# A change to a kernel

A Trainium2 kernel in Tile for eight cores. Each change is traced through the code before it is run; then its result is given, and at the end why.

## The inputs

From the reference program:

~~~python
D_MODEL = 1024
BATCH = 1
SEQ = 256
DEPTH = 1
DEC_BATCH = 1
DEC_SEQ = 1024
PAST_LEN = 128
GRID_W = 64
GLA_HEADS = 4
GLA_DK = 128
GLA_DV = 256
GLA_RANK = 16
GLA_GATE_NORM = 16.0
GLA_CHUNK = 64
GLA_QK = GLA_HEADS * GLA_DK
GLA_V = GLA_HEADS * GLA_DV
ATT_HEADS = 8
ATT_KV_HEADS = 2
ATT_HD = 128
ATT_Q = ATT_HEADS * ATT_HD
ATT_KV = ATT_KV_HEADS * ATT_HD
ROPE_THETA = 10000.0
Q_BLOCK = 128
N_EXPERTS = 16
CAPACITY_FACTOR = 2
EXPERT_FF = 2048
EPS = 1e-6
IN_SPLITS = (GLA_QK, GLA_QK, GLA_V, GLA_V, GLA_RANK, GLA_RANK, ATT_Q, ATT_KV, ATT_KV, D_MODEL, D_MODEL)
D_IN = GLA_QK * 2 + GLA_V * 2 + GLA_RANK * 2 + ATT_Q + ATT_KV * 2 + D_MODEL * 2
kernel_name = 'hybrid_gla_gqa_ec_encoder'
_drawn_inputs = setup_float32
def setup_float32(seed: int = 0) -> dict:
    key = jax.random.key(0)
    ks = jax.random.split(key, 24)
    L = DEPTH
    def nrm(k, shape, scale):
        return jax.random.normal(k, shape, jnp.float32) * scale
    return {
        'x_prompt': nrm(ks[0], (BATCH, SEQ, D_MODEL), 1.0),
        'x_sample': nrm(ks[1], (DEC_BATCH, DEC_SEQ, D_MODEL), 1.0),
        'norm_mix': 1.0 + nrm(ks[2], (L, D_MODEL), 0.02),
        'w_in': nrm(ks[3], (L, D_MODEL, D_IN), D_MODEL ** -0.5),
        'w_gk_f': nrm(ks[4], (L, GLA_RANK, GLA_QK), GLA_RANK ** -0.5),
        'b_gk_f': nrm(ks[5], (L, GLA_QK), 0.1),
        'w_gk_b': nrm(ks[6], (L, GLA_RANK, GLA_QK), GLA_RANK ** -0.5),
        'b_gk_b': nrm(ks[7], (L, GLA_QK), 0.1),
        'gla_norm': 1.0 + nrm(ks[8], (L, GLA_DV), 0.02),
        'q_norm': 1.0 + nrm(ks[9], (L, ATT_HD), 0.02),
        'k_norm': 1.0 + nrm(ks[10], (L, ATT_HD), 0.02),
        'w_o_gla': nrm(ks[11], (L, GLA_V, D_MODEL), GLA_V ** -0.5),
        'w_o_att': nrm(ks[12], (L, ATT_Q, D_MODEL), ATT_Q ** -0.5),
        'w_out': nrm(ks[13], (L, D_MODEL, D_MODEL), D_MODEL ** -0.5),
        'norm_ffn': 1.0 + nrm(ks[14], (L, D_MODEL), 0.02),
        'w_router': nrm(ks[15], (L, D_MODEL, N_EXPERTS), D_MODEL ** -0.5),
        'w_e_gate': nrm(ks[16], (L, N_EXPERTS, D_MODEL, EXPERT_FF), D_MODEL ** -0.5),
        'w_e_up': nrm(ks[17], (L, N_EXPERTS, D_MODEL, EXPERT_FF), D_MODEL ** -0.5),
        'w_e_down': nrm(ks[18], (L, N_EXPERTS, EXPERT_FF, D_MODEL), EXPERT_FF ** -0.5),
    }
def setup_float32(seed=0):
    import zlib
    import numpy as np
    out = dict(_drawn_inputs(seed))
    spreads = {}
    factors = {'norm_mix': 3.031,
     'b_gk_f': 3.864,
     'b_gk_b': 3.975,
     'gla_norm': 5.108,
     'q_norm': 8.0,
     'k_norm': 8.0,
     'norm_ffn': 3.506}
    for name, (base, spread) in spreads.items():
        noise = np.random.default_rng([zlib.crc32(name.encode()), seed]).standard_normal(out[name].shape)
        drawn = base * np.exp(spread * noise) if base else spread * noise
        out[name] = __import__('jax').numpy.asarray(drawn.astype(out[name].dtype))
    for name, factor in factors.items():
        out[name] = (out[name] * factor).astype(out[name].dtype)
    return out
def setup_inputs():
    return {k: jnp.asarray(v).astype(jnp.bfloat16) for k, v in setup_float32(0).items()}
~~~

## The kernel

This version passes the check below. Parts that the changes do not touch are left out, as marked.

~~~python
from contextlib import ExitStack
import numpy as np
import concourse.bass as bass
from concourse import mybir
F32 = mybir.dt.float32
F16 = mybir.dt.float16
BF16 = mybir.dt.bfloat16
I16 = mybir.dt.int16
ALU = mybir.AluOpType
ACT = mybir.ActivationFunctionType
AX = mybir.AxisListType
G8 = [list(range(8))]
EPS = 1e-6
NT = 10
NCMP = 5
T = 1280
GQ, GK, GV, GG, RF, AQ, AK, AV, ZA = 0, 512, 1024, 2048, 3072, 3104, 4128, 4384, 4640
def input_shard_spec():
    e = ("core_a", "core_b", "hbm")
    return {
        "w_e_gate": (None, e, None, None),
        "w_e_up": (None, e, None, None),
        "w_e_down": (None, e, None, None),
    }
def _tables():
    t = np.arange(1024)
    inv = 10000.0 ** (-np.arange(0, 64, 2, dtype=np.float32) / np.float32(64))
    ang = np.concatenate([(t // 64)[:, None] * inv, (t % 64)[:, None] * inv], axis=-1).astype(np.float32)
    sgn = np.stack([-np.sin(ang), np.sin(ang)], -1).reshape(1024, 128)
    cs = np.stack([np.repeat(np.cos(ang), 2, axis=-1), sgn], 1).reshape(8, 128, 2, 128).transpose(1, 0, 2, 3)
    j = np.arange(128)[:, None]
    i = np.arange(128)[None, :]
    same = (j // 64) == (i // 64)
    masks = np.stack([(same & (i >= j)), (same & (i <= j)), (j < i)], 1).astype(np.int16)
    return np.ascontiguousarray(cs.astype(np.float16)), np.ascontiguousarray(masks)
def kernel(tc, ins, outs):
    nc = tc.nc
    V, S, PE, PL, SY = nc.vector, nc.scalar, nc.tensor, nc.gpsimd, nc.sync
    es = ExitStack()
    pid = nc.partition_id()
    kvr = pid // 4
    gr = pid % 4
    cs_np, masks_np = _tables()
    cs_d = nc.inline_tensor(cs_np, name="rope_tab")
    masks_d = nc.inline_tensor(masks_np, name="mask_tab")
    id16_d = nc.inline_tensor(np.eye(128, dtype=np.float16), name="id16_tab")
    id32_d = nc.inline_tensor(np.eye(128, dtype=np.float32), name="id32_tab")
    iota_d = nc.inline_tensor(np.tile(np.arange(128, dtype=np.float16)[None], (128, 1)), name="iota_tab")
    cm_np = np.ones((128, T), np.float16)
    cm_np[:, 0::64] = 0
    cm_d = nc.inline_tensor(cm_np, name="chunk_tab")
    p_ = np.arange(128)[:, None]
    r_ = np.arange(8)[None, :]
    sidx = (r_ % 4) * 256 + 2 * p_ + r_ // 4
    pidx = (r_ % 4) * 64 + (r_ // 4) * 32 + p_ % 32
    key_np = np.stack([f(i) for i in (sidx, pidx) for f in (lambda i: 1.0 - i * 2.0 ** -23, lambda i: (2048 - i) * 2.0 ** -120)], 2).astype(np.float32)
    key_d = nc.inline_tensor(key_np, name="key_tab")
    sh_np = np.zeros((32, 224), np.float32)
    sh_np[np.arange(32), 96 + np.arange(32)] = 1.0
    sh_d = nc.inline_tensor(sh_np, name="shift_tab")
    cp = es.enter_context(tc.sbuf_pool(name="persist", bufs=1))
    wp = es.enter_context(tc.sbuf_pool(name="stream", bufs=6))
    id16 = cp.tile([128, 128], F16, name="id16")
    id32 = cp.tile([128, 128], F32, name="id32")
    iota = cp.tile([128, 128], F16, name="iota")
    masks = cp.tile([128, 3, 128], I16, name="masks")
    ones_bf = cp.tile([128, 128], BF16, name="ones_bf")
    S.preload_act_table_set("natural_log_exp_and_others")
    epst = cp.tile([128, 1], F32, name="epst")
    ones16 = cp.tile([128, 1], F16, name="ones16")
    nm = cp.tile([128, 8], BF16, name="nm")
    nff = cp.tile([128, 8], BF16, name="nff")
    gn = cp.tile([128, 2], BF16, name="gn")
    gn32 = cp.tile([128, 2], F32, name="gn32")
    bgk = cp.tile([128, 2], BF16, name="bgk")
    nbgk = cp.tile([128, 2], F32, name="nbgk")
    mbgk = cp.tile([128, 2], F32, name="mbgk")
    qkn = cp.tile([128, 256], BF16, name="qkn")
    wrt = cp.tile([128, 8, 16], BF16, name="wrt")
    wrs = cp.tile([128, 8, 16], F16, name="wrs")
    xo = cp.tile([128, 1024], BF16, name="xo")
    xop = cp.tile([32, 1024], BF16, name="xop")
    battn = cp.tile([128, 8, 160], F16, name="battn")
    x1T = cp.tile([128, 8, 160], F16, name="x1T")
    h2 = cp.tile([128, 1024], F16, name="h2")
    h2p = cp.tile([32, 1024], F16, name="h2p")
    shz = cp.tile([32, 224], F32, name="shz")
    ones32 = cp.tile([32, 128], F32, name="ones32")
    half16 = cp.tile([128, 1], F16, name="half16")
    zero18 = cp.tile([128, 18], F16, name="zero18")
    crank = cp.tile([128, 8], F32, name="crank")
    kc = cp.tile([128, 4], F32, name="kc")
    affa = cp.tile([128, 2, 16], F32, name="affa")
    asend = cp.tile([128, 8, 4], F32, name="asend")
    arecv = cp.tile([128, 8, 4], F32, name="arecv")
    aff, affp = affa[:, 0, :], affa[:32, 1, :]
    PL.memset(epst[:], EPS)
    PL.memset(ones_bf[:], 1.0)
    SY.dma_start(out=id16[:], in_=id16_d[:, :])
    ea = ExitStack()
    ap2 = ea.enter_context(tc.sbuf_pool(name="a2", bufs=1))
    ep1 = ExitStack()
    ap1 = ep1.enter_context(tc.sbuf_pool(name="a1", bufs=1))
    ps = ea.enter_context(tc.psum_pool(name="psa", bufs=2))
    def after(later, first):
        tc.add_manual_dep(later.ins, first.ins.name, mybir.DependencyInfo(mybir.DependencyClass.NoSync, mybir.DependencyReason.DATA), reason="queue order")
    def rsqrt(o, a, n, np_):
        i = S.activation(out=o, in_=a, func=ACT.Ln, scale=1.0 / n, bias=epst[:np_, :])
        S.activation(out=o, in_=o, func=ACT.Exp, scale=-0.5)
        return i
    def mmt(shape, dt=F32, name="mm"):
        return ps.tile(shape, dt, tag="mm", bufs=2, name=name)
    def tpt(shape, dt=F16, name="tp"):
        return ps.tile(shape, dt, tag="tp", bufs=2, name=name)
    def bgt(shape, dt=F32, name="bg"):
        return ps.tile(shape, dt, tag="bg", bufs=2, name=name)
    xs, xp = ins["x_sample"], ins["x_prompt"]
    win = ins["w_in"][0].rearrange("(k p) c -> p k c", p=128)
    w1 = ap1.tile([128, 8, 512], BF16, name="w1")
    w2 = ap1.tile([128, 8, 256], BF16, name="w2")
    wr_ = ap1.tile([128, 8, 32], BF16, name="wr_")
    csA = ap1.tile([128, 2, 2, 128], F16, name="csA")
    csB = ap1.tile([128, 6, 2, 128], F16, name="csB")
    cmk = ap2.tile([128, 512], F16, name="cmk")
    wgk = ap2.tile([32, 2, 128], BF16, name="wgk")
    hh = (pid // 2) * 128
    hTs = ap1.tile([128, 8, 8, 128], F16, name="hTs")
    hTp = ap1.tile([128, 8, 8, 32], F16, name="hTp")
    hms = ap1.tile([128, 8, 128], F16, name="hms")
    hmp = ap1.tile([128, 8, 32], F16, name="hmp")
    rown = ap1.tile([32, 160], F16, name="rown")
    rall = ap2.tile([32, 8, 160], F16, name="rall")
    hoT = ap2.tile([128, 8, 160], F16, name="hoT")
    xc = ap1.tile([128, 1024], BF16, name="xc")
    xcp = ap1.tile([32, 1024], BF16, name="xcp")
    TO = [8, 9, 0, 1, 2, 3, 4, 5, 6, 7]
    def load_w1(i):
        off = (AQ + pid * 128, AK + kvr * 128, AV + kvr * 128, GV + pid * 128)[i]
        SY.dma_start(out=w1[:, :, i * 128:(i + 1) * 128], in_=win[:, :, bass.ds(off, 128)])
    SY.dma_start(out=xcp[:], in_=xp[0, bass.ds(pid * 32, 32), :])
    SY.dma_start(out=xc[:], in_=xs[0, bass.ds(pid * 128, 128), :])
    S.dma_start(out=nm[:], in_=ins["norm_mix"][0].rearrange("(k p) -> p k", p=128))
    SY.dma_start(out=wr_[:], in_=win[:, :, RF:RF + 32])
    for i in range(4):
        load_w1(i)
    SY.dma_start(out=csA[:], in_=cs_d[:, 0:2])
    qk_b = lambda n: ins[n][0:1, :].broadcast_to([128, 128])
    PL.dma_start(out=qkn[:, 0:128], in_=qk_b("q_norm"))
    PL.dma_start(out=qkn[:, 128:256], in_=qk_b("k_norm"))
    PL.memset(wgk[:], 0.0)
    for key, x_ap, np_, dst in (("p", xcp, 32, hmp), ("s", xc, 128, hms)):
        junk = ap1.tile([128, 1024], BF16, tag="junk", bufs=1, name="junk")
        st = ap1.tile([128, 2], F32, tag="st", bufs=2, name="st")
        S.activation(out=junk[:np_], in_=x_ap[:], func=ACT.Square, accum_out=st[:np_, 0:1])
        rsqrt(st[:np_, 1:2], st[:np_, 0:1], 1024, np_)
        h = ap1.tile([128, 1024], F16, tag="h", bufs=2, name="h")
        V.tensor_scalar(out=h[:np_], in0=x_ap[:], scalar1=st[:np_, 1:2], scalar2=None, op0=ALU.mult)
        tp = tpt([128, 8, 128])
        for k in range(8):
            PE.transpose(tp[:, k, :np_], h[:np_, k * 128:(k + 1) * 128], id16[:np_, :np_])
        V.tensor_tensor(out=dst[:], in0=tp[:, :, :np_], in1=nm[:].unsqueeze(2).broadcast_to([128, 8, np_]), op=ALU.mult)
    pr = mmt([128, 512])
    for k in range(8):
        PE.matmul(pr[:32, 0:128], lhsT=wr_[:, k, :], rhs=hms[:, k, :], start=(k == 0), stop=(k == 7))
    for k in range(8):
        PE.matmul(pr[:32, 128:160], lhsT=wr_[:, k, :], rhs=hmp[:, k, :], start=(k == 0), stop=(k == 7))
    S.activation(out=rown[:], in_=pr[:32, 0:160], func=ACT.Copy, scale=-1.0)
    with tc.collective(replica_groups=G8, shared_outs=[hTp[:], hTs[:], rall[:]], sems=3) as cc:
        incp = cc.remote_dma_broadcast_einops(hTp[:].rearrange("p r k t -> p r (k t)"), hmp[:].rearrange("p k t -> p (k t)"), remote_sem=cc.sems[0], repeat="R p f -> S p R f")
        incs = cc.remote_dma_broadcast_einops(hTs[:].rearrange("p r k t -> p r (k t)"), hms[:].rearrange("p k t -> p (k t)"), remote_sem=cc.sems[1], repeat="R p f -> S p R f")
        cc.wait_inc(cc.sems[0], incp, acquire=[hTp[:]])
        incr = cc.remote_dma_broadcast_einops(rall[:], rown[:], remote_sem=cc.sems[2], repeat="R p f -> S p R f")
        cc.wait_inc(cc.sems[1], incs, acquire=[hTs[:]])
        cc.wait_inc(cc.sems[2], incr, acquire=[rall[:]])
    hTq = ap1.tile([128, 2, 8, 128], F16, name="hTq")
    qv = lambda u: (hTq[:, u].rearrange("p k (r t) -> p r k t", r=4), hTp[:, u * 4:u * 4 + 4])
    V.tensor_copy(out=qv(0)[0], in_=qv(0)[1])
    S.activation(out=qv(1)[0], in_=qv(1)[1], func=ACT.Copy)
    queue = [None]
    def late(out, in_):
        d = SY.dma_start(out=out, in_=in_)
        if queue[0] is not None:
            after(d, queue[0])
        queue[0] = d
# ... lines 185 to 189 left out
    late(masks[:], masks_d[:, :, :])
    PL.dma_start(out=wgk[0:16, 0, :], in_=ins["w_gk_f"][0][:, bass.ds(hh, 128)])
    PL.dma_start(out=wgk[16:32, 1, :], in_=ins["w_gk_b"][0][:, bass.ds(hh, 128)])
    PL.dma_start(out=bgk[:, 0:1], in_=ins["b_gk_f"][0, bass.ds(hh, 128)].rearrange("(p o) -> p o", o=1))
    PL.dma_start(out=bgk[:, 1:2], in_=ins["b_gk_b"][0, bass.ds(hh, 128)].rearrange("(p o) -> p o", o=1))
    PL.memset(ones16[:], 1.0)
    PL.memset(half16[:], 0.5)
    PL.memset(ones32[:], 1.0)
    PL.memset(zero18[:], 0.0)
    PL.memset(crank[:, 0:NCMP], 64.0 * (8 - NCMP))
    PL.memset(crank[:, NCMP:8], 64.0 * (8 - NCMP) - 0.5)
    def stream(src):
        w = wp.tile([128, 8, 512], BF16, tag="w8", name="w8")
        late(w[:], src)
        return w
# ... lines 205 to 211 left out
    late(iota[:], iota_d[:, :])
    late(kc[:], key_d[:, bass.ds(pid, 1), :].rearrange("p a b -> p (a b)"))
    late(shz[:], sh_d[:, :])
    kview = lambda n: ins[n][0].rearrange("(k p) c -> p k c", p=128)
# ... lines 216 to 218 left out
    rsq = ap2.tile([128, 10], F32, name="rsq")
    vv = ap2.tile([128, 10, 256], F16, name="vv")
    qkT = ap2.tile([128, 2, T], F16, name="qkT")
    qT, kT = qkT[:, 0, :], qkT[:, 1, :]
    gqT = ap2.tile([128, T], F16, name="gqT")
    gkT = ap2.tile([128, T], F16, name="gkT")
# ... lines 225 to 227 left out
    def pA(t):
        p = pst[t] = mmt([128, 512])
        for k in range(8):
            PE.matmul(p[:], lhsT=hTs[:, t, k, :] if t < 8 else hTq[:, t - 8, k, :], rhs=w1[:, k, :], start=(k == 0), stop=(k == 7))
    def pB(t):
        p = pst[t]
        G = ap1.tile([128, 256], F16, tag="G32", bufs=2, name="G32")
        jk = ap1.tile([128, 256], BF16, tag="jk", bufs=1, name="jk")
        st = ap1.tile([128, 4], F32, tag="st4", bufs=3, name="st4")
        S.activation(out=jk[:, 0:128], in_=p[:, 0:128], func=ACT.Square, accum_out=st[:, 0:1])
        S.activation(out=jk[:, 128:256], in_=p[:, 128:256], func=ACT.Square, accum_out=st[:, 1:2])
        rsqrt(st[:, 2:4], st[:, 0:2], 128, 128)
        S.activation(out=vv[:, t, :], in_=p[:, 256:512], func=ACT.Copy)
# ... lines 241 to 245 left out
        A = ap1.tile([128, 2, 128], F16, tag="ropeA", bufs=2, name="ropeA")
        B = ap1.tile([128, 2, 128], F16, tag="ropeB", bufs=2, name="ropeB")
        Y = ap1.tile([128, 2, 128], F16, tag="ropeY", bufs=2, name="ropeY")
        g3_ = G[:].rearrange("p (a i) -> p a i", a=2)
        sw = G[:].rearrange("p (a i w) -> p a i w", a=2, w=2)[:, :, :, ::-1]
        PL.tensor_tensor(out=B[:].rearrange("p a (i w) -> p a i w", w=2), in0=sw, in1=tab[:, 1, :].rearrange("p (i w) -> p i w", w=2).unsqueeze(1).broadcast_to([128, 2, 64, 2]), op=ALU.mult)
        V.tensor_tensor(out=A[:], in0=g3_, in1=tab[:, 0, :].unsqueeze(1).broadcast_to([128, 2, 128]), op=ALU.mult)
        lastv[0] = V.tensor_tensor(out=Y[:], in0=A[:], in1=B[:], op=ALU.add)
        ropeY[t] = Y
    def rope_T(t):
        tp = tpt([128, 2, 128])
        for a in range(2):
            PE.transpose(tp[:, a, :], ropeY[t][:, a, :], id16[:])
        S.activation(out=qkT[:, :, t * 128:(t + 1) * 128], in_=tp[:], func=ACT.Copy)
    def proj_cols(c0, n):
        pb = bgt([128, 2, 512])
        for u, (wt, dst, sc) in enumerate(((w2[:, :, 128:256], gkT, 1.0), (w2[:, :, 0:128], gqT, 128.0 ** -0.5))):
            for k in range(8):
                rhs = hTs[:, c0 // 128:c0 // 128 + 4, k, :] if c0 < 1024 else hTp[:, :, k, :]
                PE.matmul(pb[:, u, :n].rearrange("p (a b) -> p a b", b=rhs.shape[-1]), lhsT=wt[:, k, :], rhs=rhs, start=(k == 0), stop=(k == 7))
            S.activation(out=dst[:, c0:c0 + n], in_=pb[:, u, :n], func=ACT.Copy, scale=sc)
    qs = [ap2.tile([128, T], F16, tag="q16", bufs=2, name="q16") for _ in range(2)]
    khT = [ap2.tile([128, 10, 128], F16, tag="khm", bufs=2, name="khm") for _ in range(2)]
    Pm = [ap2.tile([128, 10, 128], F16, tag="Pm", bufs=2, name="Pm") for _ in range(2)]
    kh = [ap2.tile([128, 20], F32, tag="dT", bufs=2, name="dT") for _ in range(2)]
    for d in range(2):
        PL.memset(Pm[d][:], 0.0)
    gst = {}
    def gtmp(tag, dt=F32):
        return ap2.tile([128, 512], dt, tag=tag, bufs=1, name=tag)
    segs = [(0, 512), (512, 512), (1024, 256)]
    def g1(s_):
        c0, n = segs[s_]
        pb = bgt([128, 2, 512])
        for d in range(2):
            rhs = rall[:, s_ * 4:s_ * 4 + 4, 0:128] if s_ < 2 else rall[:, :, 128:160]
            PE.matmul(pb[:, d, :n].rearrange("p (a b) -> p a b", b=rhs.shape[-1]), lhsT=wgk[:, d, :], rhs=rhs, start=True, stop=True)
        for d in range(2):
# ... lines 284 to 288 left out
            S.activation(out=u[:, :n], in_=u[:, :n], func=ACT.Ln, bias=1.0)
            gst[s_, d] = [u, sp_]
    def g2(s_, d):
        c0, n = segs[s_]
        u, sp_ = gst[s_, d]
        V.tensor_tensor(out=sp_[:, :n], in0=sp_[:, :n], in1=u[:, :n], op=ALU.max)
        b = u
# ... lines 296 to 301 left out
        S.activation(out=n_[:, :n], in_=b[:, :n], func=ACT.Exp, scale=1.0 / 16)
        S.activation(out=e[:, :n], in_=b[:, :n], func=ACT.Exp, scale=-1.0 / 16)
        gst[s_, d] = [e, n_]
    def g3(s_, d):
        c0, n = segs[s_]
        e, n_ = gst[s_, d]
        nb = n // 64
        dT = kh[d][:, c0 // 64:c0 // 64 + nb]
        V.tensor_tensor(out=n_[:, :n], in0=n_[:, :n], in1=gkT[:, c0:c0 + n], op=ALU.mult)
        V.tensor_copy(out=dT, in_=e[:, :n].rearrange("p (c i) -> p c i", i=64)[:, :, 63 if d == 0 else 0])
        V.tensor_tensor(out=e[:, :n], in0=e[:, :n], in1=gqT[:, c0:c0 + n], op=ALU.mult)
        PL.tensor_copy(out=qs[d][:, c0:c0 + n], in_=e[:, :n])
        kh_ = gtmp("g_k%d" % d, F16)
        V.tensor_tensor(out=kh_[:, :n].rearrange("p (c i) -> p c i", i=64), in0=n_[:, :n].rearrange("p (c i) -> p c i", i=64),
                        in1=dT.unsqueeze(2).broadcast_to([128, nb, 64]), op=ALU.mult)
        gst[s_, d] = [e, n_, kh_]
    def g4(s_):
        c0, n = segs[s_]
        t0, nt = c0 // 128, n // 128
        pb = bgt([128, 2, 4, 128])
        for d in range(2):
            e, n_, kh_ = gst[s_, d]
            for t in range(nt):
                cs_ = slice(t * 128, (t + 1) * 128)
# ... lines 326 to 331 left out
    ET = mybir.EngineType
    ms = ExitStack()
    otp = ap2.tile([128, 2, 128], F16, name="otp")
    agp = ap2.tile([128, 8 * 256 + 256], F16, name="agp")
    ast = {}
    def a1_pe(n):
        sample = n < 8
        kb, c0 = (8, 0) if sample else (2, 1024)
        nk = kb * 128
        sp = bgt([128, 1024])
        for c in range(0, nk, 512):
            w = min(512, nk - c)
            PE.matmul(sp[:, c:c + w], lhsT=qT[:, n * 128:(n + 1) * 128], rhs=kT[:, c0 + c:c0 + c + w], start=True, stop=True)
        st = ap2.tile([128, 4], F32, tag="ast", bufs=3, name="ast")
        Pt = ap2.tile([128, 1024], F16, tag="Pt", bufs=2, name="Pt")
        ast[n] = [kb, c0, nk, st, Pt, sp]
    def a1_dve(n):
        kb, c0, nk, st, Pt, sp = ast[n]
        V.reduce_max(out=st[:, 0:1], in_=sp[:, :nk], axis=AX.X)
        V.scalar_tensor_tensor(out=st[:, 1:2], in0=st[:, 0:1], scalar=-1.0, in1=rsq[:, n:n + 1], op0=ALU.mult, op1=ALU.mult)
    def a1_act(n):
        kb, c0, nk, st, Pt, sp = ast[n]
        S.activation(out=Pt[:, :nk], in_=sp[:, :nk], func=ACT.Exp, bias=st[:, 1:2], scale=rsq[:, n:n + 1], accum_out=st[:, 2:3])
    def a2_dve(n):
        kb, c0, nk, st, Pt, sp = ast[n]
        V.reciprocal(out=st[:, 3:4], in_=st[:, 2:3])
        D = ap2.tile([128, 128], F16, tag="rdiag", bufs=2, name="rdiag")
        V.tensor_scalar(out=D[:], in0=id16[:], scalar1=st[:, 3:4], scalar2=None, op0=ALU.mult)
        ast[n].append(D)
    def a2_pe(n):
        kb, Pt, D = ast[n][0], ast[n][4], ast[n][6]
        PT = ap2.tile([128, 8, 128], F16, tag="PT", bufs=2, name="PT")
        for k0 in range(0, kb, 4):
            kn = min(4, kb - k0)
            tp = tpt([128, 4, 128], F32)
            for k in range(k0, k0 + kn):
                PE.matmul(tp[:, k - k0, :], lhsT=Pt[:, k * 128:(k + 1) * 128], rhs=D[:], start=True, stop=True)
            S.activation(out=PT[:, k0:k0 + kn, :], in_=tp[:, :kn, :], func=ACT.Copy)
        ast[n] += [None, PT]
    def a2_act(n):
        pass
    def a3_pe(n):
        kb, c0, PT = ast[n][0], ast[n][1], ast[n][8]
        o = mmt([128, 512])
        for k in range(kb):
            PE.matmul(o[:, :128], lhsT=vv[:, c0 // 128 + k, 0:128], rhs=PT[:, k, :], start=(k == 0), stop=(k == kb - 1))
        ast[n].append(o)
    def a3_dve(n):
        S.activation(out=battn[:, n, 0:128] if n < 8 else otp[:, n - 8, :], in_=ast[n][9][:, :128], func=ACT.Copy)
    S16 = [ap2.tile([128, 20, 128], F16, tag="S16", bufs=2, name="S16") for _ in range(2)]
# ... lines 382 to 384 left out
    def su(d, q, g0):
        seq = order[d][q]
        if g0 == 0:
            has_state[d][seq[0]] = False
            prev[d] = None
        grp = seq[g0:min(g0 + 8, len(seq) - 1)]
        up = bgt([128, 2, 4, 128])
        slot, cnt = {}, [0, 0]
# ... lines 393 to 397 left out
        for u, c in enumerate(grp):
            nxt, sl = seq[g0 + u + 1], slot[c]
            st = ap2.tile([128, 128], F32, tag="st%d" % d, bufs=2, name="stt")
            if prev[d] is None:
                V.tensor_copy(out=st[:], in_=sl)
            else:
                V.scalar_tensor_tensor(out=st[:], in0=prev[d][:], scalar=kh[d][:, c:c + 1], in1=sl, op0=ALU.mult, op1=ALU.add)
            PL.tensor_copy(out=S16[d][:, nxt, :], in_=st[:])
            prev[d] = st
    def go(ts):
        for t in ts:
# ... lines 409 to 411 left out
            todo = [(d, c) for c in (2 * t, 2 * t + 1) for d in range(2) if has_state[d][c]]
            for i, (d, c) in enumerate(todo):
                hf = c % 2
                PE.matmul(p[:, hf * 64:(hf + 1) * 64], lhsT=S16[d][:, c, :], rhs=qs[d][:, c * 64:(c + 1) * 64], start=False, stop=(i == len(todo) - 1))
            dv = osend[:].rearrange("p (v g) t -> p v g t", v=2)
            if t < 8:
# ... lines 418 to 421 left out
    def xchg_o():
        with tc.collective(replica_groups=G8, shared_outs=[orecv[:]], sems=1) as cc:
            inc = cc.remote_dma_broadcast_einops(orecv[:], osend[:], remote_sem=cc.sems[0], rearrange="R p S f -> S p R f")
            cc.wait_inc(cc.sems[0], inc, acquire=[orecv[:]])
    def xchg_p():
        with tc.collective(replica_groups=G8, shared_outs=[agp[:]], sems=1) as cc:
            inc = cc.remote_dma_broadcast_einops(agp[:, 0:2048].rearrange("p (r f) -> p r f", r=8), otp[:].rearrange("p a b -> p (a b)"),
                                                 remote_sem=cc.sems[0], repeat="R p f -> S p R f")
            cc.wait_inc(cc.sems[0], inc, acquire=[agp[:]])
    def unpack_p():
        for kv in range(2):
            sv = agp[:, bass.ds(gr * 256 + kvr * 64 + kv * 1024, 256)].rearrange("p (n i w) -> p n i w", n=2, w=2)
            dv = battn[:].rearrange("p (w v n) t -> p w v n t", w=2, v=2)
            for w in range(2):
                V.tensor_copy(out=dv[:, w, kv, :, 128:160], in_=sv[:, :, 0:32, w])
    def zg(g):
# ... lines 438 to 446 left out
        e = ap3.tile([128, 9, 160], F32, tag="sge", bufs=1, name="sge")[:, :b - a, :]
        S.activation(out=e, in_=zraw[:, a:b, :], func=ACT.Exp, scale=-1.0)
        S.activation(out=e, in_=e, func=ACT.Ln, bias=1.0)
        S.activation(out=sig[:, a:b, :], in_=e, func=ACT.Exp, scale=-1.0)
    def both(f, *a):
        f(*a, 0)
        f(*a, 1)
    for i, t in enumerate(TO):
        if i == 2:
            proj_cols(*segs[2])
# ... lines 457 to 508 left out
    osend = ap3.tile([128, 8, 160], F16, name="osend")
    sig = ap3.tile([128, 24, 160], F16, name="sig")
    zs = sig[:, 8:24, :]
    gs = ap3.tile([128, 8, 160], F16, name="gs")
    zraw = ap3.tile([128, 24, 160], F16, name="zraw")
    orecv = ap3.tile([128, 8, 160], F16, name="orecv")
    xoT = ap3.tile([128, 8, 160], F16, name="xoT")
    after(V.tensor_copy(out=gn32[:], in_=gn[:]), lastv[0])
    wrsop = V.tensor_tensor(out=wrs[:], in0=wrt[:], in1=nff[:].unsqueeze(2).broadcast_to([128, 8, 16]), op=ALU.mult)
    after(wrsop, lastv[0])
    def xo_T(w):
        pb = bgt([128, 8, 128])
        np_, t0, src = ((128, 0, xo), (32, 128, xop))[w]
        for k in range(8):
            PE.matmul(pb[:, k, :np_], lhsT=src[:, k * 128:(k + 1) * 128], rhs=id16[:np_, :np_], start=True, stop=True)
        S.activation(out=xoT[:, :, t0:t0 + np_], in_=pb[:, :, :np_], func=ACT.Copy)
# ... lines 525 to 534 left out
    ZG = {0: (0,), 1: (1, 2), 2: (3, 4), 3: (5, 6), 4: (7,)}
    for i in range(10):
        if i < len(pieces):
            pieces[i]()
        if i < 8:
# ... lines 540 to 560 left out
    sq = ap4.tile([128, 8, 160], BF16, name="sq")
    S.activation(out=sq[:], in_=orecv[:], func=ACT.Square)
    oa = ap4.tile([128, 4, 2, 160], F16, name="oa")
    rs = ap4.tile([128, 4, 160], F16, name="rs")
    og = orecv[:].rearrange("p (h f) t -> p h f t", f=2)
    V.tensor_tensor(out=orecv[:], in0=orecv[:], in1=gs[:], op=ALU.mult)
    for hq in range(2):
# ... lines 568 to 571 left out
        r32 = ap4.tile([128, 2, 160], F32, tag="r32", bufs=2, name="r32")
        S.activation(out=r32[:], in_=p[:], func=ACT.Ln, scale=1.0 / 256, bias=epst[:])
        S.activation(out=rs[:, hq * 2:hq * 2 + 2, :], in_=r32[:], func=ACT.Exp, scale=-0.5)
        for hf in range(2):
            V.tensor_tensor(out=oa[:, hq * 2:hq * 2 + 2, hf, :], in0=og[:, hq * 2:hq * 2 + 2, hf, :], in1=rs[:, hq * 2:hq * 2 + 2, :], op=ALU.mult)
    mT = ap4.tile([128, 8, 160], F16, name="mT")
    tbs = ap4.tile([128, 8, 160], F32, name="tbs")
    def outproj(p, w, mt, rhs, last=True):
        for k in range(8):
            m = PE.matmul(p, lhsT=w[mt // 4][:, k, (mt % 4) * 128:(mt % 4 + 1) * 128], rhs=rhs(k), start=(k == 0), stop=(last and k == 7))
            if w is woa and mt == 3 and k == 0:
                after(m, rsmm)
    for mts in ((0, 1, 2, 3, 4, 5), (6, 7)):
        pb = bgt([128, 2, 512])
        for mt in mts:
            outproj(pb[:, (mt % 6) // 3, (mt % 3) * 160:(mt % 3 + 1) * 160], woa, mt, lambda k: battn[:, k, :])
        for hb in range((len(mts) + 2) // 3):
            sub = mts[hb * 3:hb * 3 + 3]
            V.tensor_tensor(out=tbs[:, sub[0]:sub[0] + len(sub), :], in0=zs[:, 8 + sub[0]:8 + sub[0] + len(sub), :],
                            in1=pb[:, hb, :len(sub) * 160].rearrange("p (u t) -> p u t", t=160), op=ALU.mult)
    for mt0 in (0, 3, 6):
        nn = min(3, 8 - mt0)
        pa = mmt([128, 3, 160])
        for u in range(nn):
            outproj(pa[:, u, :], wog, mt0 + u, lambda k: oa[:, k // 2, k % 2, :])
        ta = ap4.tile([128, 3, 160], F32, tag="ta", bufs=2, name="ta")
        V.tensor_tensor(out=ta[:, :nn, :], in0=zs[:, mt0:mt0 + nn, :], in1=pa[:, :nn, :], op=ALU.mult)
        V.tensor_tensor(out=mT[:, mt0:mt0 + nn, :], in0=ta[:, :nn, :], in1=tbs[:, mt0:mt0 + nn, :], op=ALU.add)
    sqT = ap4.tile([128, 8, 160], BF16, name="sqT")
# ... lines 601 to 608 left out
        S.activation(out=sqT[:, mt0:mt0 + nn, :], in_=x1T[:, mt0:mt0 + nn, :], func=ACT.Square)
# ... lines 610 to 615 left out
    s4 = ap4.tile([128, 5, 2], F32, name="s4")
# ... lines 617 to 641 left out
    bp = eb.enter_context(tc.sbuf_pool(name="b1", bufs=1))
    pb_ = eb.enter_context(tc.psum_pool(name="psb", bufs=2))
    def pt(shape, dt=F32, tag="g", bufs=2):
        return pb_.tile(shape, dt, tag=tag, bufs=bufs, name="pb_" + tag)
    with tc.collective(replica_groups=G8, shared_outs=[arecv[:]], sems=1) as cc:
        inc = cc.remote_dma_broadcast_einops(arecv[:], asend[:], remote_sem=cc.sems[0], rearrange="R p S f -> S p R f")
        cc.wait_inc(cc.sems[0], inc, acquire=[arecv[:]])
    H = bp.tile([128, 8, 1024], F16, tag="H", bufs=2, name="H")
    Hp = bp.tile([32, 8, 1024], F16, tag="Hp", bufs=1, name="Hp")
    def gather(dst, src, dstp, srcp):
        with tc.collective(replica_groups=G8, shared_outs=[dst[:], dstp[:]], sems=1) as cc:
            inc = cc.remote_dma_broadcast_einops(dst[:], src[:], remote_sem=cc.sems[0], repeat="R p f -> S p R f")
            inc += cc.remote_dma_broadcast_einops(dstp[:], srcp[:], remote_sem=cc.sems[0], repeat="R p f -> S p R f")
            cc.wait_inc(cc.sems[0], inc, acquire=[dst[:], dstp[:]])
    with tc.collective(replica_groups=G8, shared_outs=[H[:], Hp[:]], sems=2) as cc:
        incp = cc.remote_dma_broadcast_einops(Hp[:], h2p[:], remote_sem=cc.sems[0], repeat="R p f -> S p R f")
        inch = cc.remote_dma_broadcast_einops(H[:], h2[:], remote_sem=cc.sems[1], repeat="R p f -> S p R f")
        cc.wait_inc(cc.sems[0], incp, acquire=[Hp[:]])
        cc.wait_inc(cc.sems[1], inch, acquire=[H[:]])
    def pack(dst, src):
        for q in range(4):
            SY.dma_start(out=dst[q * 32:(q + 1) * 32, :, :], in_=src[:].rearrange("p (b q) f -> p q b f", q=4)[:, q])
    Hq = bp.tile([128, 2, 1024], F16, tag="Hq", bufs=1, name="Hq")
# ... lines 665 to 667 left out
    def load_now(view, shape, hold=None):
        i = nload[0]
        nload[0] += 1
        if i % 10 >= 6:
            w = bp.tile([128, 8, 512], BF16, tag="w8b", bufs=4, name="w8b")
        else:
            w = wp.tile([128, 8, 512], BF16, tag="w8", name="w8")
        if hold is not None:
            PL.tensor_copy(out=w[0:1, 0, 0:1], in_=hold)
        w = w[:].rearrange("p a b -> p (a b)").rearrange("p (k f) -> p k f", k=shape)
        SY.dma_start(out=w, in_=view)
        return w
    def load(view, shape):
        return pre.pop(0) if pre else load_now(view, shape)
    def in_views(j, c):
        for n in ("w_e_gate", "w_e_up"):
            yield ins[n][0, j].rearrange("(k p) f -> p k f", p=128)[:, :, c * 512:(c + 1) * 512], 8
    def out_view(j, c):
        return ins["w_e_down"][0, j].rearrange("(k p) d -> p k d", p=128)[:, :, c * 256:(c + 1) * 256], 16
    for c in range(4):
        for n, (v, k) in enumerate(in_views(0, c)):
            pre.append(load_now(v, k, hold=None if 2 * c + n < 4 else H[0:1, 0, 0:1]))
    for c in range(2):
        pre.append(load_now(*out_view(0, c), hold=H[0:1, 0, 0:1]))
    rank = bp.tile([128, 8, 4], F32, name="rank")
    PL.memset(rank[:], 0.0)
    rkp = bp.tile([128, 2, 2], F32, name="rkp")
    xeT = []
    kp = bp.tile([128, 2, 2], F32, name="kp")
    RBp = bp.tile([128, 2, 256], F32, name="RBp")
    def row_bcast(j):
        rb = [pt([128, 512], tag="u") for _ in range(2)] if j == 0 else None
        if j:
            ro = pt([128, 1024], tag="o", bufs=1)
            rb = [ro[:, 0:512], ro[:, 512:1024]]
        for hb in range(2):
            for u in range(4):
                PE.matmul(rb[hb][:, u * 128:(u + 1) * 128], lhsT=arecv[:, hb * 4 + u, j:j + 1].broadcast_to([128, 128]), rhs=id32[:], start=True, stop=True)
        return rb
    def row_copy(rb):
        RB = bp.tile([128, 1024], F32, tag="RB", bufs=2, name="RB")
        S.activation(out=RB[:, 0:512], in_=rb[0][:], func=ACT.Copy)
        V.tensor_copy(out=RB[:, 512:1024], in_=rb[1][:])
        return RB
    def row_bcast_p():
        Dp = bp.tile([32, 2, 8, 32], F32, name="Dp")
        V.tensor_tensor(out=Dp[:], in0=arecv[:32, :, 2:4].rearrange("p r j -> p j r").unsqueeze(3).broadcast_to([32, 2, 8, 32]),
                        in1=id32[:32, :32].unsqueeze(1).unsqueeze(1).broadcast_to([32, 2, 8, 32]), op=ALU.mult)
        rbp = pt([128, 2, 256], tag="t", bufs=2)
        PE.matmul(rbp[:].rearrange("p a b -> p (a b)"), lhsT=ones32[:], rhs=Dp[:].rearrange("p j r i -> p (j r i)"), start=True, stop=True)
        kpp = pt([128, 512], tag="t", bufs=2)
        for q in range(4):
            PE.matmul(kpp[:, 0:4].rearrange("p (b j) -> p b j", j=2), lhsT=shz[:, 96 - 32 * q:224 - 32 * q],
                      rhs=arecv[:32].rearrange("p (b q) f -> p q b f", q=4)[:, q, :, 2:4], start=(q == 0), stop=(q == 3))
        V.tensor_copy(out=kp[:].rearrange("p b j -> p (b j)"), in_=kpp[:, 0:4])
        S.activation(out=RBp[:], in_=rbp[:], func=ACT.Copy)
    scratch = bp.tile([128, 8, 1024], F16, tag="H", bufs=2, name="scratch")
    def route(j):
        nv = NCMP if j == 0 else 8
        RB = row_copy(row_bcast(j))
        rs_ = pt([128, 8], tag="g" if j == 0 else "t")
        rp_ = pt([128, 10], tag="g" if j == 0 else "t")
        PE.matmul(rs_[:], lhsT=id16[:], rhs=zero18[:, 0:8], start=True, stop=False)
        for n, r in enumerate((5, 0, 1, 6, 2, 3, 7, 4)):
            C = scratch[:, n, :]
            if r < nv:
                V.tensor_scalar(out=C, in0=RB[:], scalar1=arecv[:, r, j:j + 1], scalar2=None, op0=ALU.is_lt)
            else:
                S.activation(out=C, in_=RB[:], func=ACT.Sign, scale=-1.0, bias=arecv[:, r, j:j + 1])
            for t in range(8):
                PE.matmul(rs_[:, t:t + 1], lhsT=C[:, t * 128:(t + 1) * 128], rhs=(ones16 if r < nv else half16)[:], start=False, stop=(n == 7 and t == 7))
        if j == 0:
            V.tensor_tensor(out=rank[:, :, 0], in0=rs_[:], in1=crank[:], op=ALU.add)
        else:
            V.tensor_copy(out=rank[:, :, 1], in_=rs_[:])
        OT = bp.tile([128, 8, 128], F16, tag="OT", bufs=1, name="OT")
        OTp = bp.tile([128, 2, 32], F16, tag="OTp", bufs=2, name="OTp")
        for r in range(8):
            V.tensor_scalar(out=OT[:, r, :], in0=iota[:], scalar1=rank[:, r, j:j + 1], scalar2=None, op0=ALU.is_equal)
        if j == 0:
            row_bcast_p()
        PE.matmul(rp_[:], lhsT=id16[:], rhs=zero18[:, 0:10], start=True, stop=False)
        for b in range(2):
            Cp = bp.tile([128, 256], F16, tag="Cp", bufs=2, name="Cp")
            V.tensor_scalar(out=Cp[:], in0=RBp[:, j, :], scalar1=kp[:, b, j:j + 1], scalar2=None, op0=ALU.is_lt)
            for r in range(8):
                PE.matmul(rp_[:32, 2 + r:3 + r], lhsT=Cp[:, r * 32:(r + 1) * 32], rhs=ones16[:], start=False, stop=False)
            for t in range(2):
                PE.matmul(rp_[:, t:t + 1], lhsT=Cp[:, t * 128:(t + 1) * 128], rhs=ones16[:], start=False, stop=(b == 1 and t == 1))
        V.tensor_copy(out=rkp[:, :, j], in_=rp_[:, 0:2])
        V.tensor_copy(out=rank[:32, :, 2 + j], in_=rp_[:32, 2:10])
        for b in range(2):
            V.tensor_scalar(out=OTp[:, b, :], in0=iota[:, :32], scalar1=rkp[:, b, j:j + 1], scalar2=None, op0=ALU.is_equal)
        xe = bp.tile([128, 8, 160], F16, tag="xeT", bufs=2, name="xeT")
        for d0 in (0, 3, 6):
            nd = min(3, 8 - d0)
            p = pt([128, 3, 160], tag="g" if j == 0 else "t")
            for u in range(nd):
                ds_ = slice((d0 + u) * 128, (d0 + u + 1) * 128)
                for r in range(8):
                    PE.matmul(p[:, u, 0:128], lhsT=H[:, r, ds_], rhs=OT[:, r, :], start=(r == 0), stop=(r == 7))
            for u in range(nd):
                ds_ = slice((d0 + u) * 128, (d0 + u + 1) * 128)
                for b in range(2):
                    PE.matmul(p[:, u, 128:160], lhsT=Hq[:, b, ds_], rhs=OTp[:, b, :], start=(b == 0), stop=(b == 1))
            V.tensor_tensor(out=xe[:, d0:d0 + nd, :], in0=p[:, :nd, :], in1=nff[:, d0:d0 + nd].unsqueeze(2).broadcast_to([128, nd, 160]), op=ALU.mult)
        xeT.append(xe)
    def combine_weights():
        rrecv = bp.tile([128, 8, 4], F32, name="rrecv")
        with tc.collective(replica_groups=G8, shared_outs=[rrecv[:]], sems=1) as cc:
            inc = cc.remote_dma_broadcast_einops(rrecv[:], rank[:], remote_sem=cc.sems[0], rearrange="R p S f -> S p R f")
            cc.wait_inc(cc.sems[0], inc, acquire=[rrecv[:]])
        Sg = bp.tile([128, 16, 128], F16, name="Sg")
        Sgp = bp.tile([32, 8, 32], F16, name="Sgp")
        Sgq = bp.tile([128, 2, 32], F16, name="Sgq")
        for e0 in range(0, 16, 8):
            tp = pt([128, 8, 128], F16, tag="t")
            for u in range(8):
                e = e0 + u
                gt = bp.tile([128, 128], F16, tag="gt", bufs=3, name="gt")
                V.tensor_scalar(out=gt[:], in0=iota[:], scalar1=rrecv[:, e // 2, e % 2:e % 2 + 1], scalar2=aff[:, e:e + 1], op0=ALU.is_equal, op1=ALU.mult)
                PE.transpose(tp[:, u, :], gt[:], id16[:])
            V.tensor_copy(out=Sg[:, e0:e0 + 8, :], in_=tp[:])
        tp = pt([128, 8, 128], F16, tag="t")
        tpf = tp[:].rearrange("p a b -> p (a b)")
        for b in range(2):
            gq = bp.tile([32, 128], F16, tag="gq", bufs=2, name="gq")
            for q in range(4):
                e = (b * 4 + q) * 2
                V.tensor_scalar(out=gq[:, q * 32:(q + 1) * 32], in0=iota[:32, :32], scalar1=rrecv[:32, e // 2, 2:3], scalar2=affp[:, e:e + 1], op0=ALU.is_equal, op1=ALU.mult)
            PE.transpose(tpf[:, b * 32:(b + 1) * 32], gq[:], id16[:32, :32])
        for r in range(8):
            gt = bp.tile([32, 32], F16, tag="gtp", bufs=3, name="gtp")
            V.tensor_scalar(out=gt[:], in0=iota[:32, :32], scalar1=rrecv[:32, r, 3:4], scalar2=affp[:, 2 * r + 1:2 * r + 2], op0=ALU.is_equal, op1=ALU.mult)
            PE.transpose(tpf[:32, 64 + r * 32:96 + r * 32], gt[:], id16[:32, :32])
        V.tensor_copy(out=Sgq[:], in_=tpf[:, 0:64].rearrange("p (b t) -> p b t", t=32))
        V.tensor_copy(out=Sgp[:], in_=tpf[:32, 64:320].rearrange("p (e t) -> p e t", t=32))
        return Sg, Sgp, Sgq
    x1 = bp.tile([128, 1024], F32, name="x1")
    x1p = bp.tile([32, 1024], F32, name="x1p")
    res = bp.tile([128, 1024], BF16, name="res")
    resp = bp.tile([32, 1024], BF16, name="resp")
    groups = ((128, 0, x1, res), (32, 1, x1p, resp))
    def ffn_in(j, hid, cs):
        for c in cs:
            wg, wu = [load(v, k) for v, k in in_views(j, c)]
            for f0, nf in ((0, 3), (3, 1)):
                pg = pt([128, 3, 160], tag="g")
                pu = pt([128, 3, 160], tag="u")
                for (w, p) in ((wg, pg), (wu, pu)):
                    for u in range(nf):
                        for k in range(8):
                            PE.matmul(p[:, u, :], lhsT=w[:, k, (f0 + u) * 128:(f0 + u + 1) * 128], rhs=xeT[j][:, k, :], start=(k == 0), stop=(k == 7))
                sl = bp.tile([128, 3, 160], F32, tag="sl", bufs=2, name="sl")
                S.activation(out=sl[:, :nf, :], in_=pg[:, :nf, :], func=ACT.Silu)
                V.tensor_tensor(out=hid[:, c * 4 + f0:c * 4 + f0 + nf, :], in0=sl[:, :nf, :], in1=pu[:, :nf, :], op=ALU.mult)
    def ffn_out(j, hid, c, yb, ybp):
        wd = load(*out_view(j, c))
        p = pt([128, 3, 160], tag="g")
        for u in range(2):
            for k in range(16):
                PE.matmul(p[:, u, :], lhsT=wd[:, k, u * 128:(u + 1) * 128], rhs=hid[:, k, :], start=(k == 0), stop=(k == 15))
        yT = bp.tile([128, 2, 160], F16, tag="yT", bufs=2, name="yT")
        S.activation(out=yT[:], in_=p[:, :2, :], func=ACT.Copy)
        tp = pt([128, 8, 128], F16, tag="t")
        for u in range(2):
            PE.transpose(tp[:, u, :], yT[:, u, 0:128], id16[:])
            PE.transpose(tp[:32, 2 + u, :], yT[:, u, 128:160], id16[:])
        V.tensor_copy(out=yb[:, c * 256:(c + 1) * 256], in_=tp[:, 0:2, :].rearrange("p a b -> p (a b)"))
        V.tensor_copy(out=ybp[:, c * 256:(c + 1) * 256], in_=tp[:32, 2:4, :].rearrange("p a b -> p (a b)"))
    hid = [bp.tile([128, 16, 160], F16, tag="hid", bufs=1, name="hid") for _ in range(2)]
    yb = [bp.tile([128, 1024], F16, tag="yb", bufs=1, name="yb") for _ in range(2)]
    ybp = [bp.tile([32, 1024], F16, tag="ybp", bufs=1, name="ybp") for _ in range(2)]
    route(0)
    ffn_in(0, hid[0], range(1))
    route(1)
    Sg, Sgp, Sgq = combine_weights()
    ffn_in(0, hid[0], range(1, 4))
    for c in range(4):
        ffn_out(0, hid[0], c, yb[0], ybp[0])
    Y0 = bp.tile([128, 8, 1024], F16, tag="H", bufs=2, name="Y0")
    Y0p = bp.tile([32, 8, 1024], F16, tag="Hp", bufs=1, name="Y0p")
    gather(Y0, yb[0], Y0p, ybp[0])
    Y0q = bp.tile([128, 2, 1024], F16, tag="Hq", bufs=1, name="Y0q")
    pack(Y0q, Y0p)
    ffn_in(1, hid[1], range(3))
    for (np_, w, x_, dst) in groups:
        p = pt([128, 1024], tag="o", bufs=1)
        for c in range(2):
            cs_ = slice(c * 512, (c + 1) * 512)
            if w == 0:
                for r in range(8):
                    PE.matmul(p[:, cs_], lhsT=Sg[:, 2 * r, :], rhs=Y0[:, r, cs_], start=(r == 0), stop=False)
            else:
                for b in range(2):
                    PE.matmul(p[:32, cs_], lhsT=Sgq[:, b, :], rhs=Y0q[:, b, cs_], start=(b == 0), stop=False)
            for k in range(c * 4, c * 4 + 4):
                PE.matmul(p[:np_, k * 128:(k + 1) * 128], lhsT=x1T[:, k, w * 128:w * 128 + np_], rhs=id16[:], start=False, stop=(k == c * 4 + 3))
        V.tensor_copy(out=x_[:], in_=p[:np_])
    ffn_in(1, hid[1], range(3, 4))
    Y1 = bp.tile([128, 4, 8, 256], F16, tag="H", bufs=2, name="Y1")
    Y1p = bp.tile([32, 4, 8, 256], F16, tag="Hp", bufs=1, name="Y1p")
    O = bp.tile([128, 4, 8, 256], BF16, tag="H", bufs=2, name="O")
    Op = {}
    def combine(cs):
        for c in cs:
            cs_ = slice(c * 256, (c + 1) * 256)
            p = pt([128, 512], tag="u")
            for (np_, w, x_, dst) in groups:
                Y = (Y1, Y1p)[w]
                for r in range(8):
                    PE.matmul(p[:np_, w * 256:(w + 1) * 256], lhsT=Sgp[:, r, :] if w else Sg[:, 2 * r + 1, :], rhs=Y[:, c, r, :], start=(r == 0), stop=(r == 7))
                V.tensor_tensor(out=dst[:, cs_], in0=p[:np_, w * 256:(w + 1) * 256], in1=x_[:, cs_], op=ALU.add)
    def gather2(ycs, ocs):
        pairs = []
        for c in ycs:
            cs_ = slice(c * 256, (c + 1) * 256)
            pairs += [(Y1[:, c], yb[1][:, cs_]), (Y1p[:, c], ybp[1][:, cs_])]
        ny = len(pairs)
        if ocs:
            opair = bp.tile([32, 2, 8, 256], BF16, tag="w8b", bufs=4, name="Op")
            for u, c in enumerate(ocs):
                Op[c] = opair[:, u]
        for c in ocs:
            cs_ = slice(c * 256, (c + 1) * 256)
            pairs += [(O[:, c], res[:, cs_]), (Op[c], resp[:, cs_])]
        parts = [q for q in (pairs[:ny], pairs[ny:]) if q]
        with tc.collective(replica_groups=G8, shared_outs=[d for d, _ in pairs], sems=len(parts)) as cc:
            incs = []
            for sem, q in zip(cc.sems, parts):
                inc = 0
                for d, s_ in q:
                    inc += cc.remote_dma_broadcast_einops(d, s_, remote_sem=sem, repeat="R p f -> S p R f")
                incs.append(inc)
            for sem, q, inc in zip(cc.sems, parts, incs):
                cc.wait_inc(sem, inc, acquire=[d for d, _ in q])
    def store(c):
        cs_ = slice(c * 256, (c + 1) * 256)
        for kv in range(2):
            SY.dma_start(out=outs[1][0].rearrange("(g p kv) d -> kv p g d", g=4, kv=2)[kv][:, :, cs_], in_=O[:, c, kv * 4:kv * 4 + 4, :])
            S.dma_start(out=outs[0][0].rearrange("(g kv i) d -> kv i g d", g=4, kv=2)[kv][:, :, cs_], in_=Op[c][:, kv * 4:kv * 4 + 4, :])
    ffn_out(1, hid[1], 0, yb[1], ybp[1])
    ffn_out(1, hid[1], 1, yb[1], ybp[1])
    gather2((0, 1), ())
    ffn_out(1, hid[1], 2, yb[1], ybp[1])
    ffn_out(1, hid[1], 3, yb[1], ybp[1])
    combine((0, 1))
    gather2((2, 3), (0, 1))
    store(0)
    store(1)
    combine((2, 3))
    gather2((), (2, 3))
    store(2)
    store(3)
    eb.close()
    es.close()
~~~

## The check

Each version is built for the chip and then run in the instruction-level simulator with its race detector on. The run must end, and the outputs must be finite and agree with the reference within bounds. A version can fail by a data race, a semaphore race, a deadlock, NaN or inf, wrong values, a read of memory that it has not written, or a refusal by the build. The simulator fills memory that was never written with NaN and refuses most reads of bytes that still belong to an earlier tile. Tile gives a tile its slot at its first write; tiles of one tag take their slots in the order in which the code first writes them, while other ready work may be reordered; a deadlock over slots is found when the kernel is built.

## Change 1, to the kernel above

~~~diff
--- before.py
+++ after.py
@@ -2,6 +2,8 @@
 import numpy as np
 import concourse.bass as bass
 from concourse import mybir
+from concourse.libnrt import PhysicalAddress
+from concourse.replica_groups import get_dma_mask_from_physical, logical_to_physical_core_id
 F32 = mybir.dt.float32
 F16 = mybir.dt.float16
 BF16 = mybir.dt.bfloat16
@@ -869,6 +871,11 @@
     Y1p = bp.tile([32, 4, 8, 256], F16, tag="Hp", bufs=1, name="Y1p")
     O = bp.tile([128, 4, 8, 256], BF16, tag="H", bufs=2, name="O")
     Op = {}
+    PL.memset(O[:], 0.0)
+    for u in range(2):
+        opair = bp.tile([32, 2, 8, 256], BF16, tag="w8b", bufs=4, name="Op")
+        PL.memset(opair[:], 0.0)
+        Op[2 * u], Op[2 * u + 1] = opair[:, 0], opair[:, 1]
     def combine(cs):
         for c in cs:
             cs_ = slice(c * 256, (c + 1) * 256)
@@ -884,23 +891,26 @@
             cs_ = slice(c * 256, (c + 1) * 256)
             pairs += [(Y1[:, c], yb[1][:, cs_]), (Y1p[:, c], ybp[1][:, cs_])]
         ny = len(pairs)
-        if ocs:
-            opair = bp.tile([32, 2, 8, 256], BF16, tag="w8b", bufs=4, name="Op")
-            for u, c in enumerate(ocs):
-                Op[c] = opair[:, u]
         for c in ocs:
             cs_ = slice(c * 256, (c + 1) * 256)
             pairs += [(O[:, c], res[:, cs_]), (Op[c], resp[:, cs_])]
-        parts = [q for q in (pairs[:ny], pairs[ny:]) if q]
-        with tc.collective(replica_groups=G8, shared_outs=[d for d, _ in pairs], sems=len(parts)) as cc:
-            incs = []
-            for sem, q in zip(cc.sems, parts):
-                inc = 0
-                for d, s_ in q:
-                    inc += cc.remote_dma_broadcast_einops(d, s_, remote_sem=sem, repeat="R p f -> S p R f")
-                incs.append(inc)
-            for sem, q, inc in zip(cc.sems, parts, incs):
-                cc.wait_inc(sem, inc, acquire=[d for d, _ in q])
+        with tc.collective(replica_groups=G8, shared_outs=[d for d, _ in pairs], sems=(ny > 0) + (len(pairs) > ny)) as cc:
+            inc = 0
+            for d, s_ in pairs[:ny]:
+                inc += cc.remote_dma_broadcast_einops(d, s_, remote_sem=cc.sems[0], repeat="R p f -> S p R f")
+            if ocs:
+                for arm in tc.SwitchCoreId([ET.Pool]):
+                    me = arm.logical % 8
+                    to = logical_to_physical_core_id(arm.logical - me, arm.node_id_4)
+                    pa = PhysicalAddress.from_phys(to, node_id=arm.node_id_4)
+                    for d, s_ in pairs[ny:]:
+                        cc.remote_dma(d[:, me, :], s_, remote_sem=cc.sems[-1], pid=pa.pnc, routing_id=pa.rid,
+                                      dma_engine_mask=get_dma_mask_from_physical(arm.pa.phys, to))
+                    if me == 0:
+                        total = sum(get_dma_mask_from_physical(logical_to_physical_core_id(arm.logical + r, arm.node_id_4), to).bit_count() for r in range(8))
+                        cc.wait_inc(cc.sems[-1], total * (len(pairs) - ny), acquire=[d for d, _ in pairs[ny:]])
+            if ny:
+                cc.wait_inc(cc.sems[0], inc, acquire=[d for d, _ in pairs[:ny]])
     def store(c):
         cs_ = slice(c * 256, (c + 1) * 256)
         for kv in range(2):
~~~

### Trace

1. The diff, hunk by hunk.
 - Imports: `PhysicalAddress`, `get_dma_mask_from_physical` and `logical_to_physical_core_id` are added.
 - After `Op = {}`: `PL.memset(O[:], 0.0)` on a tile of tag "H" (bufs=2), and a loop that creates both `opair` tiles of tag "w8b" (bufs=4), clears each and fills `Op[0..3]`.
 - In `gather2`: the creation of `opair` goes, and so do the `parts` loops. Y pairs still use `remote_dma_broadcast_einops` on `cc.sems[0]`.
 - O pairs now use `cc.remote_dma` on `cc.sems[-1]` inside `tc.SwitchCoreId([ET.Pool])`. Their wait sits under `if me == 0`, and the Y wait comes last.
 - `store` and `combine` are unchanged.

2. Names. `ET` is set by `ET = mybir.EngineType`, earlier in the same function. `Op` keys: u=0 gives 0 and 1, u=1 gives 2 and 3, so `Op[c]` exists for every c that `gather2` and `store` use. The keyword `pid=pa.pnc` does not alter the local `pid`. The definitions of the new helpers are not printed, so their behaviour is not guessed at.

3. Tag "H": does the early memset of O disturb the slots? First writes used to go H, scratch, Y0, Y1, O. Now O is written by the memset, ahead of `gather2((0, 1), ())`, so the order is H, scratch, Y0, O, Y1. H and scratch hold the two slots, and both see their last reads in `route(1)`. Y0 takes one freed slot and O the other. Y1 then needs Y0's slot. Y0 is read by the `lhsT=Sg[:, 2 * r, :]` matmuls and Y0 is complete on its core by then; those lines stand before the memset and need nothing from Y1. No cycle arises. Every core runs the same allocation, so addresses agree across cores.

4. Tag "w8b": are four slots enough with both `opair` tiles live? `load_now` uses w8b when i % 10 >= 6. The ten preloads are i=0..9, of which 6, 7, 8, 9 fill four slots. `ffn_out(0, ...)` for c=2 and 3 takes i=10 and 11. `ffn_in(1, ..., range(3))` takes 12 to 17, so 16 and 17 go to w8b. The last `ffn_in(1, ...)` takes 18 and 19. Down loads of expert 1 are i=20..23, in "w8". The two `opair` memsets come after 18 and 19 in the code, so they take the slots of 16 and 17, whose readers are the c=2 matmuls. Those end without needing `Op`. Bytes per slot: the weight has 8*512*2 = 8192, `opair` 2*8*256*2 = 8192. Size and order both hold.

5. Operands. `PL.memset` writes SBUF in bf16; the Trainium skill bars GpSimd from PSUM only, and neither tile is there. `d[:, me, :]` of `O[:, c]` is [128, 256] and matches `res[:, cs_]`; for `Op[c]` it is [32, 256] and matches `resp[:, cs_]`. All three uses are legal in shape.

6. Semaphore counts per call.
 - `gather2((0, 1), ())`: ny=4, len=4, so sems = 1 + 0. The switch is skipped, and the wait uses `cc.sems[0]` with the broadcast's inc.
 - `gather2((2, 3), (0, 1))`: ny=4, len=8, sems = 2. Y uses `sems[0]`, O uses `sems[1]`.
 - `gather2((), (2, 3))`: ny=0, len=4, sems = 1, so `sems[-1]` is `sems[0]`, and the Y wait is skipped.
 Does one wait ever see two kinds of increment? No call puts Y and O on one semaphore. On the receiver the expected total is the sum over r=0..7 of mask bits from core r to core 0, times 4 copies; each sender passes the same mask function with itself and `to`. If each selected engine posts one increment, the two match. The Trainium skill states that each participating engine's last descriptor is a +1 write to the semaphore, which fits; the convention of a masked remote copy is not printed.

7. Can core 0 hang in the switch? Its Pool waits for O pieces from all eight cores before waiting for Y. In the second call the Y broadcasts stand before the switch on every core, and the O sources `res` for columns 0 to 511 come from `combine((0, 1))`, which reads Y1 chunks delivered by the first call. No sender needs core 0 to pass this wait first. The waits do not form a circle.

8. Could the memset land after the remote data on core 0? O and Op are listed in `shared_outs`, and the memset precedes the collective in program order as a tracked write to the same tile. Tile orders it ahead of the hand-over. The third call writes columns of c=2 and 3, disjoint from the stores of 0 and 1.

9. Who writes the bytes that `store` reads? On core 0, `O[:, c, r, :]` receives r=0..7 from all senders, including itself, and the acquire covers it. On cores 1 to 7, take me=5: the arm computes `to = logical_to_physical_core_id(arm.logical - me, ...)`, which is the group's core 0, and sends `res` into `d[:, 5, :]` there. No line sends anything to core 5's own O. Even its own slice of `res` does not go into its own O. The removed broadcast with `repeat="R p f -> S p R f"` was the only writer of those bytes.

10. Consequence on cores 1 to 7. The sole writer of O there is `PL.memset(O[:], 0.0)`, and of Op the memset of `opair`. The read is of written memory, so no NaN and no refused read. `store(0)` to `store(3)` still run on every core and cover all rows and columns of `outs[1]` and `outs[0]`. Seven cores therefore write complete outputs of zeros, finite and wrong.

11. Does that matter to the check? The kernel's `input_shard_spec` splits only three weights, and no printed line shards the outputs: each core is given full `outs` and the previous version filled them identically on all eight. Printed lines do not say whether one core's copy is compared or all. A compare of every copy meets zeros on seven cores. A compare of the first core alone meets correct data.

12. Weighing. Slots, shapes, counts and ordering close in steps 3 to 8. What stays is steps 9 and 10: on every schedule cores 1 to 7 finish with zeros in both outputs where the earlier kernel gave the full result. The forecast is finite but wrong values. The remaining chance of a pass rests on only core 0's copy being judged, in which case the riskiest access is the remote write into core 0's O, closed by the `total * (len(pairs) - ny)` wait.

Verdict before the run: it gives wrong values (chance of passing: 42 in 100).

### Result

The version passed the check.

## Why change 1 passed

A near version read memory that it had not written, or went out of bounds:

~~~text
concourse.bass_interp.WorkerFailure: Worker process crashed during simulation: 2 (exit code 1), 4 (exit code 1), 5 (exit code 1), 6 (exit code 1), 7 (exit code 1), 8 (exit code 1)
Worker 2 raised RuntimeError: Attempt to read data for sbuf tensor O_3410 (id: 383) accessed memory that's potentially conflicting with
- Y0_3044 (line 850, id: 362)
(The other workers' errors are in this exception's `raised`, and on stderr.)
~~~

From that version to this one:

~~~diff
--- before.py
+++ after.py
@@ -872,4 +872,9 @@
     O = bp.tile([128, 4, 8, 256], BF16, tag="H", bufs=2, name="O")
     Op = {}
+    PL.memset(O[:], 0.0)
+    for u in range(2):
+        opair = bp.tile([32, 2, 8, 256], BF16, tag="w8b", bufs=4, name="Op")
+        PL.memset(opair[:], 0.0)
+        Op[2 * u], Op[2 * u + 1] = opair[:, 0], opair[:, 1]
     def combine(cs):
         for c in cs:
@@ -887,8 +892,4 @@
             pairs += [(Y1[:, c], yb[1][:, cs_]), (Y1p[:, c], ybp[1][:, cs_])]
         ny = len(pairs)
-        if ocs:
-            opair = bp.tile([32, 2, 8, 256], BF16, tag="w8b", bufs=4, name="Op")
-            for u, c in enumerate(ocs):
-                Op[c] = opair[:, u]
         for c in ocs:
             cs_ = slice(c * 256, (c + 1) * 256)
~~~

The easiest break is `store(c)` on the seven cores whose `me` is not 0. It reads `O[:, c, ...]` and `Op[c]` on every core, yet `cc.remote_dma(d[:, me, :], s_, ...)` is addressed to the group's first core only. On the others nothing remote fills either buffer.

`PL.memset(O[:], 0.0)` and `PL.memset(opair[:], 0.0)` keep this right. They give both buffers a local first write, hence written bytes.

The near version lacks the two memsets. There "H" is taken by H, scratch, Y0, Y1, so the next tile would inherit Y0's slot. The message fits: a read of `O_3410` met bytes still belonging to `Y0_3044`. Six workers are listed; workers 1 and 3 are not. Worker 1 is likely the collecting core, though the numbering is not printed, and nothing printed says why worker 3 is absent. `Op` would likely have failed the same way (not run).

The rule against reading bytes of an earlier tile comes from the stated check and the message. The finite zeros stored elsewhere were accepted, so likely only the collecting core's copy is compared; no printed line says so.

On that core `total * (len(pairs) - ny)` orders the stores after all pieces. By the tools' rules the join pads the arms that announce nothing, so the other seven do not hang. The pass settles nothing about the chip.

The trace in hindsight. Steps 9 and 10 found the right fact, zeros on seven cores. Step 11 left open whether one copy or all is compared, and step 12 still forecast wrong values. Its zeros "on every schedule" are true; the forecast assumed that every copy is judged. The printed code pointed the other way: `if me == 0` and `to = logical_to_physical_core_id(arm.logical - me, ...)` collect the output on one core, and the two memsets serve only to make the other cores' stores readable.

Step 7 is false where it says Pool "waits for O pieces from all eight cores before waiting for Y". `cc.wait_inc` only declares a count here, and later accesses to its `acquire` buffers wait for it. Steps 6 and 7 also never asked what the stores after the join wait for on cores whose arm announces no count; the padding at the join closes that.

Step 6's per-engine increments were assumed; the pass agrees with them. Its factor of 4 copies per call, and step 4's slots and 8192 bytes, recount correctly.

To carry over. When a broadcast becomes a send to one core while every core still runs the stores, check that the other cores write those buffers locally first, and settle which core's output the check compares before calling finite filler a fault.
